# A change to a kernel

A Trainium2 kernel in Tile. Each change is traced through the code before it is run; then its result is given, and at the end why.

## The inputs

From the reference program:

~~~python
D_MODEL = 1024
BATCH = 1
SEQ = 512
DEPTH = 1
MIX_WIDTH = D_MODEL
MLSTM_WIDTH = MIX_WIDTH // 2
MLSTM_HEADS = 4
MLSTM_HEAD_DIM = MLSTM_WIDTH // MLSTM_HEADS
MLSTM_CHUNK = 128
MLSTM_M_INIT = -1e30
HYENA_WIDTH = MIX_WIDTH - MLSTM_WIDTH
HYENA_GROUPS = 4
HYENA_GROUP_DIM = HYENA_WIDTH // HYENA_GROUPS
HYENA_ORDER = 2
HYENA_DIRS = 2
HYENA_BANDS = 16
HYENA_EMB_DIM = 1 + 2 * HYENA_BANDS
HYENA_FILTER_HIDDEN = 64
HYENA_WINDOW_SHIFT = 0.05
HYENA_SLOW_DECAY = -math.log(1e-2) / 1.5
HYENA_FAST_DECAY = -math.log(1e-2) / 0.3
SHORT_CONV = 3
N_GATE_COLS = 4 * MLSTM_HEADS
PROJ_COLS = 4 * MLSTM_WIDTH + N_GATE_COLS + (HYENA_ORDER + 1) * HYENA_WIDTH
N_EXPERTS = 16
EC_CAPACITY_FACTOR = 2
EXPERT_FF = 2 * D_MODEL
RMS_EPS = 1e-6
kernel_name = 'hybrid_mlstm_hyena_ec_moe_encoder'
~~~

The reference program's inputs, by name, type and shape:

~~~text
x: float32 [1, 512, 1024]
c: float32 [1, 1024]
w_ada: float32 [1, 1024, 6144]
b_ada: float32 [1, 6144]
g_mix: float32 [1, 1024]
w_in: float32 [1, 1024, 3600]
b_in: float32 [1, 3600]
conv_qk_w: float32 [1, 3, 1024]
conv_qk_b: float32 [1, 1024]
mlstm_norm_g: float32 [1, 512]
conv_hy_w: float32 [1, 3, 1536]
conv_hy_b: float32 [1, 1536]
hy_w1: float32 [1, 33, 64]
hy_b1: float32 [1, 64]
hy_w2: float32 [1, 64, 64]
hy_b2: float32 [1, 64]
hy_w3: float32 [1, 64, 2048]
hy_freq: float32 [1, 64]
hy_deltas: float32 [1, 2048]
hy_bias: float32 [1, 2, 512]
hyena_norm_g: float32 [1, 512]
w_out: float32 [1, 1024, 1024]
g_ffn: float32 [1, 1024]
w_router: float32 [1, 1024, 16]
w_gate: float32 [1, 16, 1024, 2048]
w_up: float32 [1, 16, 1024, 2048]
w_down: float32 [1, 16, 2048, 1024]
g_final: float32 [1024]
~~~

## The kernel

This version passes the check below. Parts that the changes do not touch are left out, as marked.

~~~python
import math
import numpy as np
import concourse.bass as bass
import concourse.tile as tile
from concourse import mybir
F32 = mybir.dt.float32
F32R = mybir.dt.float32r
I32 = mybir.dt.int32
AF = mybir.ActivationFunctionType
OP = mybir.AluOpType
AX = mybir.AxisListType
PSUM = bass.MemoryType.PSUM
DRAM = bass.MemoryType.DRAM
S = 512
D = 1024
KT = D // 128
NT = S // 128
H = 4
E = 16
CAP = 64
FF = 2048
EPS = 1e-6
PRIO = 400
TC = {"schedule_with_timeline_sim": True}
MAGIC = 12582912.0
# ... lines 26 to 28 left out
def shape_constants():
    f = np.arange(128)
    i = np.arange(128)
    th = np.pi * (2 * f + 1) / 1024.0
    mats = []
    for r in range(4):
        ang = np.outer(4 * i + r, th)
        mats += [np.cos(ang), np.sin(ang)]
    mats += [m.T for m in mats]
    dft = np.ascontiguousarray(np.stack(mats, 1)).reshape(128, 16 * 128).astype(np.float32)
    t = np.linspace(0.0, 1.0, S, dtype=np.float32)
    w = (np.float32(2.0 * math.pi) * np.arange(S, dtype=np.float32)) / np.float32(S)
    bands = np.linspace(1e-4, 15, 16, dtype=np.float32)
    bw = (bands[None, :] * w[:, None]).astype(np.float32)
    z = np.concatenate([t[:, None], np.cos(bw), -np.sin(bw)], axis=1).astype(np.float32)
    order = np.concatenate([np.arange(r, S, 4) for r in range(4)])
    zt = np.ascontiguousarray(z[order].T)
    negt = np.ascontiguousarray((-t[order]).reshape(4, 128).T)
    ident = np.eye(128, dtype=np.float32)
    iota = np.broadcast_to(-1.0 - np.arange(64, dtype=np.float32), (128, 64))
    sel16 = np.zeros((128, 16), np.float32)
    for g in range(4):
        for e in range(16):
            sel16[32 * g + e, e] = 1.0
    cst = np.concatenate([ident, iota, sel16, negt], axis=1).astype(np.float32)
    selg = np.zeros((128, 128), np.float32)
    for g, q in GATES:
        for h in range(4):
# ... lines 57 to 63 stand in the diff
    f = np.float32
    hyp = np.zeros((128, H_END), f)
# ... lines 66 to 73 stand in the diff
    par[:, :C_SG] = k["cst"]
    par[:, C_SG:C_CT] = k["selg"]
    b_in = v["b_in"][0]
    rows = [v["g_mix"][0], b_in[0:1024], b_in[1536:2048], b_in[2064:3600], v["conv_qk_w"][0], v["conv_qk_b"][0],
            v["conv_hy_w"][0], v["conv_hy_b"][0], v["mlstm_norm_g"][0], v["hyena_norm_g"][0], v["g_ffn"][0]]
    hyp[:, H_VR:H_VR + 128] = np.concatenate([r.reshape(-1, 128) for r in rows], 0)
    par[:, C_CT:C_CT + 8] = v["c"][0].reshape(128, 8)
    w_in = v["w_in"][0].reshape(8, 128, 3600).transpose(1, 0, 2)
    for g, q in GATES:
        par[q:q + 4, C_GB] = b_in[2048 + 4 * g:2052 + 4 * g]
    wr = np.zeros((128, 8, 32), f)
    wr[:, :, 0:16] = v["w_router"][0].reshape(8, 128, 16).transpose(1, 0, 2)
    par[:, C_WR:C_WR + 256] = wr.reshape(128, 256)
    return {"dft": k["dft"], "hyp": hyp, "par": par, "wg": w_in[:, :, 2048:2064].reshape(128, 128)}
# ... lines 88 to 98 stand in the diff
def body(tc, a, out, dbg=None):
    nc = tc.nc
    pe, act, dve, pool, sp = nc.tensor, nc.scalar, nc.vector, nc.gpsimd, nc.sync
    from contextlib import ExitStack
    with ExitStack() as ctx:
        cp = ctx.enter_context(tc.tile_pool(name="c", bufs=1))
        bp = ctx.enter_context(tc.tile_pool(name="b", bufs=1))
        pp = ctx.enter_context(tc.tile_pool(name="p", bufs=1, space=PSUM))
        dp = ctx.enter_context(tc.tile_pool(name="d", bufs=1, space=DRAM))
# ... lines 108 to 111 left out
        def slot8(tag, dt=F32, n=2048):
            return bp.tile([128, 2064 if tag == "k" else 2048], dt, name=nm(tag), tag=tag, bufs=SLOTS[tag])[:, 0:n]
        def half(dt=F32):
            return bp.tile([128, 1024], dt, name=nm("w"), tag="w", bufs=4)
        def half2(dt=F32, n=2):
            return half(dt).rearrange("p (a c) -> p a c", a=n)
        def t2(tag, p=128, n=512, dt=F32):
            return bp.tile([p, 516 if tag == "M" else n], dt, name=nm(tag), tag=tag, bufs=TEMPS[tag])[:, 0:n]
        def small(n, p=128, tag="s_", bufs=4):
            return bp.tile([p, n], F32, name=nm(tag), tag=tag, bufs=bufs)
        def bank(tag):
            return pp.tile([128, 512], F32, name=nm("ps"), tag=tag, bufs=BANKS[tag])
        pinned = [False]
        def pin(ins):
            return tc.keep_in_program_order(ins) if pinned[0] else ins
        def mm(o, l, r, start=True, stop=True):
            return pin(pe.matmul(o, l, r, start=start, stop=stop))
        def mm3(o, l, r, start=True, stop=True):
            mm(o, l[0], r[0], start=start, stop=False)
            mm(o, l[0], r[1], start=False, stop=False)
            mm(o, l[1], r[0], start=False, stop=stop)
        def q4(t):
# ... lines 134 to 140 stand in the diff
            act.dma_start(dlt, a["hy_deltas"].rearrange("o (r c) -> (o r) c", c=512))
            par = cp.tile([128, C_END], F32, name="par")
            act.dma_start(par, a["par"])
            w3 = slot8("l")
            for q in range(2):
                sp.dma_start(w3[64 * q:64 * q + 64, :], a["hy_w3"][0])
            dftm = slot8("d")
            sp.dma_start(dftm, a["dft"])
        def load_x(tag):
            r = []
            for i in range(2):
                t = slot8(tag)
                sp.dma_start(t.rearrange("p (a c) -> p a c", a=2),
# ... lines 154 to 156 left out
        ident = par[:, C_ID:C_ID + 128]
        iota = par[:, C_IO:C_IO + 64]
        sel16 = par[:, C_S16:C_S16 + 16]
        negt = par[:, C_NT:C_NT + 4]
        selg = par[0:32, C_SG:C_SG + 128]
        cT, gb = par[:, C_CT:C_CT + 8], par[:, C_GB:C_GB + 1]
# ... lines 163 to 166 left out
        def transpose(o, i):
            k = i.shape[0]
            pin(pe.transpose(o, i, ident[0:k, 0:k]))
        def split(v, hi, lo, eng=None):
            act.copy(hi, v)
            (eng or dve).tensor_tensor(lo, v, hi.bitcast(F32), op=OP.subtract)
        _k = {}
# ... lines 174 to 236 stand in the diff
        dve.tensor_copy(sel4[0:4, 512:1024], dlt)
        dve.tensor_tensor(sel4[0:4, 1024:1536], dlt, sel4[0:4, 512:1024].bitcast(F32), op=OP.subtract)
        dab = slot8("s")
        for b in (2, 3, 0, 1):
            ps = bank("S")
            for n in (512, 1024):
                mm(ps, sel4[0:4, b * 128:(b + 1) * 128], sel4[0:4, n:n + 512], start=(n == 512), stop=(n == 1024))
            act.activation(dab[:, b * 512:(b + 1) * 512], ps, AF.Abs)
        vps = bank("S")
        transpose(vps[:, 0:128], hyp[:, H_VR:H_VR + 128])
        vcol = cp.tile([128, 128], F32, name="vcol")
# ... lines 248 to 250 left out
        hcols = cp.tile([128, 8], F32, name="hcols")
        dve.tensor_scalar(hcols[:, 0:4], vcol[:, VB_O:VB_O + 4], 0.5, None, op0=OP.mult)
        dve.tensor_scalar(hcols[:, 4:8], vcol[:, VG_M:VG_M + 4], 0.5, None, op0=OP.mult)
        def spectrum(Xc, Xs, uc, us, scale=None):
            def pair(u, cs, r, ops):
                p0, p2 = bank("S"), bank("S")
                mm(p2, dft(0, r + 2, cs), u[:, r + 2, :])
                mm(p0, dft(0, r, cs), u[:, r, :])
                f2 = t2("H")
                if scale is None:
                    act.copy(f2, p2)
                else:
                    act.mul(f2, p2, scale)
                o = [t2("H")] if len(ops) > 1 else []
                for v, op in zip(o + [f2], ops):
                    if scale is None:
                        dve.tensor_tensor(v, p0, f2, op=op)
                    else:
                        dve.scalar_tensor_tensor(v, p0, scale, f2, op0=OP.mult, op1=op)
                return o + [f2]
            both, add, sub = (OP.add, OP.subtract), (OP.add,), (OP.subtract,)
            def put(X, terms):
                for m, p, q, op in terms:
                    ew("spectra").tensor_tensor(X[:, m], p, q, op=op)
            ac, bc = pair(uc, 0, 0, both)
            cc, dc = pair(uc, 0, 1, both) if uc is us else pair(uc, 0, 1, add) + pair(us, 0, 1, sub)
            put(Xc, ((0, ac, cc, OP.add), (2, ac, cc, OP.subtract)))
            cs_, ds = pair(us, 1, 1, both) if uc is us else pair(us, 1, 1, add) + pair(uc, 1, 1, sub)
            put(Xc, ((1, bc, ds, OP.subtract), (3, bc, ds, OP.add)))
            as_, bs = pair(us, 1, 0, both)
            put(Xs, ((0, as_, cs_, OP.add), (2, as_, cs_, OP.subtract),
                     (1, bs, dc, OP.add), (3, bs, dc, OP.subtract)))
        KF = {}
        kfd = dp.tile([2, 128, 2048], F32, name="kfd")
        for o in (1, 0):
            plus, minus = q4(slot8("s")), q4(slot8("s"))
            for q in range(4):
                hs = []
                for d in range(2):
                    bs = slice((2 * o + d) * 512, (2 * o + d + 1) * 512)
# ... lines 291 to 299 stand in the diff
                ew("filters").tensor_tensor(minus[:, q, :], hs[0], hs[1], op=OP.subtract)
                if q == 0:
                    hb = t2("I", 1, 512)
                    pool.dma_start(hb, a["hy_bias"][0, o:o + 1, :])
                    dve.tensor_tensor(plus[0:1, 0, :], plus[0:1, 0, :], hb, op=OP.add)
            Kc, Ks = q4(slot8("k")), q4(slot8("k"))
            spectrum(Kc, Ks, plus, minus, 1.0 / 512)
            KF[o] = Kc, Ks
            if o == 1:
                for n, t in enumerate((Kc, Ks)):
                    sp.dma_start(kfd[n], t.rearrange("p a c -> p (a c)"))
        w_ada = a["w_ada"][0].rearrange("(p k) c -> p k c", k=8)
# ... lines 312 to 317 stand in the diff
                    sp.dma_start(w, w_ada[:, k, 0:2048])
                    w = [w[:, 0:1024], w[:, 1024:2048]]
                else:
                    w = [half(), half()]
# ... lines 322 to 330 stand in the diff
            for j in range(4):
                pool.dma_start(m[32 * j:32 * j + 32, :],
                               a["b_ada"][0:1, (4 * g + j) * 512:(4 * g + j + 1) * 512].to_broadcast([32, 512]))
            dve.tensor_tensor(m, ps, m, op=OP.add)
            ada_m.append(m)
            yield
        def ada_cols(o, m, js):
            ps = bank("R")
# ... lines 339 to 341 left out
            for n, j in enumerate(js):
                dve.tensor_copy(o[:, n, :].rearrange("p (j s) -> p j s", j=2), v[:, j:j + 2, :, 0])
        mod1 = cp.tile([128, 2, 8], F32, name="mod1")
        A1 = cp.tile([128, 8], F32, name="A1")
        hh, hl = [], []
        hT = []
# ... lines 348 to 354 stand in the diff
            for i in range(4):
                dve.tensor_scalar(xt[i], xt[i], rs[:, i:i + 1], None, op0=OP.mult)
            for _ in ada(0):
                pass
            ada_cols(mod1, ada_m[0], (0, 2))
            dve.scalar_tensor_tensor(A1, mod1[:, 1, :], 1.0, vcol[:, VG_MIX:VG_MIX + 8], op0=OP.add, op1=OP.mult)
            hh, hl = [slot8("a", F32R), slot8("a", F32R)], [slot8("a", F32R), slot8("a", F32R)]
            for k in range(8):
                ps = bank("R")
                for i in range(4):
                    transpose(ps[:, i * 128:(i + 1) * 128], xt[i][:, k * 128:(k + 1) * 128])
                v = t2("I")
                act.activation(v, ps, AF.Identity, bias=mod1[:, 0, k:k + 1], scale=A1[:, k:k + 1])
                hi, lo = (t[k // 4][:, (k % 4) * 512:(k % 4 + 1) * 512] for t in (hh, hl))
                dve.tensor_copy(hi, v)
                ew("tokens").tensor_tensor(lo, v, hi.bitcast(F32), op=OP.subtract)
                hT.append((hi, lo))
        scr = dp.tile([2, 1024], F32, name="scr")
        mod2 = cp.tile([128, 2, 8], F32, name="mod2")
        def later():
            for n, j_mod, j_gate in ((0, 2, 0), (1, 0, 2)):
                yield from ada(n + 1)
# ... lines 377 to 382 left out
        w_in = a["w_in"][0].rearrange("(k p) c -> p k c", p=128)
        Q, K, V, O, X1, X2, Z = 0, 512, 1024, 1536, 2064, 2576, 3088
        starts = {"Z": Z, "Q": Q, "K": K, "V": V, "X1": X1, "X2": X2, "O": O}
        halves = [(starts[n], g) for n in ORDER if n in starts for g in range(2)]
        ready, last_in = [], [None]
        def prep():
            if not halves:
                return
            c0, g = halves.pop(0)
            with first(PRIO):
                wh, wl = (slot8(t, F32R).rearrange("p (k c) -> p k c", k=8) for t in "hl")
                for t in (0, 4):
                    w = half2(n=4)
                    last_in[0] = sp.dma_start(w, w_in[:, t:t + 4, c0 + 256 * g:c0 + 256 * g + 256]).ins
                    split(w, wh[:, t:t + 4], wl[:, t:t + 4], ew("w_in"))
            ready.append((c0, wh, wl))
        def in_chunk(c0, done, tokens=False):
            for g in range(2):
# ... lines 401 to 403 left out
                assert at == c0
# ... lines 405 to 452 left out
        def long_conv(u, o):
# ... lines 454 to 465 left out
                    ew("products").tensor_tensor(o_, p, q, op=OP.mult)
                ew("products").tensor_tensor(c, t[0], t[1], op=OP.subtract)
                ew("products").tensor_tensor(s, t[2], s, op=OP.add)
            def put(terms):
                for o_, p, q, op in terms:
                    ew("folds").tensor_tensor(o_, p, q, op=op)
# ... lines 472 to 478 left out
            ds, bs = fold(Xs)
# ... lines 480 to 482 left out
        at = {}
# ... lines 484 to 486 left out
        def gates():
# ... lines 488 to 499 left out
            gt, gB, gC, gD = t2("M"), t2("M"), t2("M"), t2("M")
# ... lines 501 to 550 left out
        def cm_row(n):
            d = n % 2
            c0, dg = t2("M"), t2("M")
# ... lines 554 to 558 left out
        def weights():
            return bp.tile([128, 1280], F32, name=nm("pt"), tag="pt", bufs=2)
        def stage(h, rows):
            pts = [weights() for _ in range(2)]
            for si in range(4):
# ... lines 564 to 566 left out
                for d in range(2):
# ... lines 568 to 574 left out
                    if n > 128:
                        act.activation(v[:, off.start - rg.start:off.stop - rg.start], cmb[:, off], AF.Exp, bias=bias,
                                       scale=-1.0)
# ... lines 578 to 640 left out
                ew("norm").tensor_tensor(z2[:, r], z2[:, r], zrs[:, 4 * r:4 * r + 4].unsqueeze(2).to_broadcast([128, 4, 128]),
                                   op=OP.mult)
# ... lines 643 to 651 left out
                ew("mix").tensor_tensor(mixT[4 + c][1], v, mixT[4 + c][0].bitcast(F32), op=OP.subtract)
# ... lines 653 to 663 left out
        for _ in rest:
# ... lines 665 to 667 left out
        gt2 = cp.tile([128, 512], F32, name="gt2")
        for q in range(2):
            act.dma_start(gt2[64 * q:64 * q + 64, :], scr[1:2, q * 512:(q + 1) * 512].to_broadcast([64, 512]))
        ps = bank("R")
# ... lines 672 to 676 left out
        dve.tensor_tensor(wra, wr, A2.unsqueeze(2).to_broadcast([128, 8, 32]), op=OP.mult)
        w_out = a["w_out"][0].rearrange("(k p) c -> p k c", p=128)
# ... lines 679 to 692 left out
        xt = load_x("a")
        gt1 = [t2("I"), t2("I")]
        for q in range(2):
            act.dma_start(gt1[q], scr[0:1, q * 512:(q + 1) * 512].to_broadcast([128, 512]))
        def out_proj(i, q):
            ps = bank("P")
            cs_ = slice(q * 512, (q + 1) * 512)
            for n, k in enumerate((4, 5, 6, 7, 0, 1, 2, 3)):
                yield n
                mm3(ps, [t[:, i * 128:(i + 1) * 128] for t in mixT[k]], wo[q, k], start=(k == 4), stop=(k == 3))
            t = t2("H")
            dve.tensor_tensor(t, ps, gt1[q], op=OP.mult)
            dve.tensor_tensor(xt[i][:, cs_], xt[i][:, cs_], t, op=OP.add)
        mixh, mixl = slot8("s", F32R), slot8("s", F32R)
        for h in range(4):
            mixT[h] = tuple(t[:, h * 512:(h + 1) * 512] for t in (mixh, mixl))
        xn2 = [slot8("h"), slot8("h")]
        xn2 = [xn2[i // 2][:, (i % 2) * 1024:(i % 2 + 1) * 1024] for i in range(4)]
        aff = cp.tile([128, 4, 16], F32, name="aff")
        trg = t2("M", dt=F32R)
        tri, geq = trg[:, 0:129], trg[:, 136:264].rearrange("p (i a e) -> p i a e", i=4, a=2)
        tmp = t2("I", n=128)
        pool.affine_select(out=tmp, in_=one.to_broadcast([128, 128]), pattern=[[1, 128]], compare_op=OP.is_ge, fill=0.0,
                           base=0, channel_multiplier=-1)
        dve.tensor_copy(tri[:, 0:128], tmp)
        dve.tensor_copy(tri[:, 128:129], one)
        lg4 = {}
        lgb = bank("R")
        def turned(i, q):
            ps = bank("S")
            for k in range(4):
                transpose(ps[:, k * 128:(k + 1) * 128], xt[i][:, (4 * q + k) * 128:(4 * q + k + 1) * 128])
            v = t2("V")
            if q and i == 3:
                act.copy(v[:, 0:256], ps[:, 0:256])
                dve.tensor_copy(v[:, 256:512], ps[:, 256:512])
            else:
                act.copy(v, ps)
            yield
            if i == 3:
                for k in range(4):
                    mm(lgb[:, 48:64], v[:, k * 128:(k + 1) * 128], wra[:, 4 * q + k, 0:16],
                       start=(q == 0 and k == 0), stop=(q == 1 and k == 3))
            else:
                if q == 0:
                    lg4[i] = bank("R")
                for k in range(4):
                    mm(lg4[i][32 * k:32 * k + 32, 0:128], wra[:, 4 * q + k, :], v[:, k * 128:(k + 1) * 128],
                       start=(q == 0), stop=(q == 1))
                if q:
                    lgs = t2("M", n=128)
                    act.copy(lgs, lg4[i][:, 0:128])
                    yield
                    mm(lgb[:, 16 * i:16 * i + 16], lgs, sel16)
# ... lines 747 to 761 stand in the diff
            dve.tensor_reduce(out=mx, in_=lg, axis=AX.X, op=OP.max, negate=True)
            af = aff[:, i, :]
            act.activation(af, lg, AF.Exp, bias=mx, accum_out=sm)
            dve.reciprocal(sm, sm)
            dve.tensor_scalar(af, af, sm, None, op0=OP.mult)
# ... lines 767 to 782 stand in the diff
        todo = []
        early = [out_proj(*st) for st in STEPS[:EARLY]]
        for g in early:
            for n in g:
                if n == 7:
                    break
        head_out(3)
        for m, st in enumerate(STEPS):
            for n in [7] if m < EARLY else out_proj(*st):
                for t in todo:
                    if t[1] and t[1][0] == n:
                        t[1].pop(0)
                        next(t[0], None)
            if m < EARLY:
                next(early[m], None)
# ... lines 798 to 800 left out
            todo.append((turned(*st), list(FOLLOW)))
        if dbg:
            dbg("mixh", [t.bitcast(F32) for t, _ in mixT])
            dbg("mixl", [t.bitcast(F32) for _, t in mixT])
        for t in todo:
            for _ in t[0]:
                pass
# ... lines 808 to 824 stand in the diff
        dve.tensor_tensor(geq[:, :, 1], aff, tiles(least[:, 0:16]), op=OP.is_equal)
        rank = bank("R")
        mm(rank[:, 0:128], tri[:, 0:128], geq.rearrange("p i a e -> p (i a e)"), stop=False)
# ... lines 828 to 858 stand in the diff
                t = [slot8(tag)]
            o = []
            nk = src.shape[1] // len(t)
            for n, v in enumerate(t):
# ... lines 863 to 870 stand in the diff
                o += [v[:, m:m + 512] for m in range(0, v.shape[1], 512)]
            return o
        gfin = [t2("M"), t2("M")]
        part = cp.tile([128, len(LAST), 4], F32, name="part")
        for q in range(2):
            act.dma_start(gfin[q], a["g_final"].rearrange("(o c) -> o c", o=1)[:, q * 512:(q + 1) * 512]
                          .to_broadcast([128, 512]))
        def gather(xsT, oh, banks):
            for k in range(8):
                if k % (4 // banks) == 0:
                    ps = bank("S")
                m = k % (4 // banks)
                v = ps[:, m * 128:(m + 1) * 128]
                for i in range(4):
                    mm(v, xn2[i][:, k * 128:(k + 1) * 128], oh[:, i].rearrange("p q s -> p (q s)"),
# ... lines 886 to 888 left out
                else:
                    act.activation(xsT[:, k, :], v, AF.Identity, bias=mod2[:, 0, k:k + 1], scale=A2[:, k:k + 1])
                yield
        xs2 = slot8("x").rearrange("p (a k s) -> p a k s", a=2, k=8)
        for e in range(E):
# ... lines 894 to 902 stand in the diff
                for _ in range(LEAD if e == 0 else 8):
                    next(gathered)
            es = slice((e % 2) * 64, (e % 2) * 64 + 64)
            gu = [bank(t) for t in "PPRR"]
            for k in range(8):
                next(gathered, None)
                wgt, wut = (ring(w[e, :, k, :].rearrange("p (n c) -> p n c", n=2)) for w in (w_gate, w_up))
                for j in range(4):
                    mm(gu[j][0:64, :], xsT[:, k, es], wgt[j], start=(k == 0), stop=(k == 7))
                    mm(gu[j][64:128, :], xsT[:, k, es], wut[j], start=(k == 0), stop=(k == 7))
            pinned[0] = False
            hidT = [t2("M").rearrange("p (f s) -> p f s", f=8) for _ in range(2)]
            for j in range(4):
                gs = t2("I")
                if j % 2:
                    dve.tensor_copy(gs, gu[j])
                else:
                    act.copy(gs, gu[j])
                ps = bank("S")
# ... lines 922 to 924 left out
                sg = t2("I")[:, 0:256].rearrange("p (q s) -> p q s", q=4)
                act.activation(sg, pv[:, :, 0, :], AF.Silu)
                dve.tensor_tensor(hidT[j // 2][:, j % 2 * 4:j % 2 * 4 + 4, :], pv[:, :, 1, :], sg, op=OP.mult)
            o2 = t2("H").rearrange("p (a q s) -> p a q s", a=4, q=2)
            for q in range(2):
                pool.tensor_copy(o2[:, :, q, :], oh[:, :, e % 2, :])
            ps = bank("S")
            for i in range(4):
                transpose(ps[:, i * 128:(i + 1) * 128], o2[:, i].rearrange("p q s -> p (q s)"))
            ohT = t2("H", dt=F32R)
            act.copy(ohT, ps)
            after = None
            xv = [v.rearrange("p (a c) -> p a c", a=2) for v in xt]
            for b, (c0, h) in enumerate(LAST if e == E - 1 else ((0, 512),)):
                ctx2 = ctx.enter_context(ExitStack())
                dn = bank("R")
                kn = 1024 // h
                cols = w_down[e].rearrange("p k (a c) -> p k a c", a=2)[:, :, :, c0:c0 + h]
                for g in range(16 // kn):
                    if after and g == 16 // kn - 1:
                        ctx2.enter_context(tc.issue_after(after))
# ... lines 946 to 952 stand in the diff
                            o = (2 * k + q) * h
                            mm(dn[64 * q:64 * q + 64, 0:h], hidT[f // 8][:, f % 8, :], wd[o // 512][:, o % 512:o % 512 + h],
                               start=(f == 0), stop=(f == 15))
# ... lines 956 to 966 stand in the diff
                            ps = bank("S")
                            mm(ps, ohT[:, i * 128:(i + 1) * 128], ys[q])
                            dve.scalar_tensor_tensor(xv[i][:, q], ps, aff[:, i, e:e + 1], xv[i][:, q], op0=OP.mult,
                                                     op1=OP.add)
# ... lines 971 to 1001 stand in the diff
def kernel(**inputs):
    import concourse.bacc as bacc
    from concourse.bass_utils import run_bass_kernel_spmd
    nc = bacc.Bacc("TRN2", target_bir_lowering=False, num_devices=1)
    data = {n: np.ascontiguousarray(inputs[n]) for n in _INS}
    data.update(packed(data))
    arrays, args = {}, {}
    for n, v in data.items():
        arrays[f"in_{n}_dram"] = v
        args[n] = nc.dram_tensor(f"in_{n}_dram", v.shape, mybir.dt.from_np(v.dtype), kind="ExternalInput").ap()
    out = nc.dram_tensor("out_0_dram", (1, S, D), F32, kind="ExternalOutput").ap()
# ... lines 1013 to 1016 left out
~~~

## The check

Each version is built for the chip and then run in the instruction-level simulator with its race detector on. The run must end, and the outputs must be finite and agree with the reference within bounds. A version can fail by a data race, a semaphore race, a deadlock, NaN or inf, wrong values, a read of memory that it has not written, or a refusal by the build. The simulator fills memory that was never written with NaN and refuses most reads of bytes that still belong to an earlier tile. Tile gives a tile its slot at its first write; tiles of one tag take their slots in the order in which the code first writes them, while other ready work may be reordered; a deadlock over slots is found when the kernel is built.

## Change 1, to the kernel above

~~~diff
--- before.py
+++ after.py
@@ -57,7 +57,7 @@
             selg[4 * g + h:32:16, q + h] = 1.0
     return {"dft": dft, "cst": np.ascontiguousarray(cst), "zt": zt, "selg": selg}
 C_ID, C_IO, C_S16, C_NT, C_SG, C_CT, C_GB, C_WR, C_END = 0, 128, 192, 208, 212, 340, 348, 349, 605
-H_ZT, H_W1, H_W2, H_B, H_VR, H_END = 0, 512, 576, 704, 707, 835
+H_ZT, H_W1, H_W2, H_B, H_VR, H_END = 0, 512, 576, 640, 643, 771
 GATES = ((0, 0), (1, 64), (2, 32), (3, 96))
 def packed(v):
     k = shape_constants()
@@ -66,8 +66,7 @@
     hyp[0:33, H_ZT:H_ZT + 512] = k["zt"]
     hyp[0:33, H_W1:H_W1 + 64] = v["hy_w1"][0]
     for h in (0, 64):
-        for g in (0, 64):
-            hyp[h:h + 64, H_W2 + g:H_W2 + g + 64] = v["hy_w2"][0]
+        hyp[h:h + 64, H_W2:H_W2 + 64] = v["hy_w2"][0]
         for j, n in enumerate(("hy_b1", "hy_b2", "hy_freq")):
             hyp[h:h + 64, H_B + j] = v[n][0]
     par = np.zeros((128, C_END), f)
@@ -88,11 +87,21 @@
 SLOTS = {"h": 2, "l": 2, "s": 4, "k": 3, "a": 4, "x": 2, "d": 1}
 TEMPS = {"H": 4, "I": 3, "V": 2, "M": 5}
 BANKS = {"P": 3, "S": 2, "R": 3}
-SHARE = {"spectra": "vvpvvpvp", "products": "vvpvvp", "folds": "vvvvvvvppvppvvpv", "norm": "pvpv", "w3": "pppv", "filters": "p", "tokens": "vpvv", "w_in": "vp", "w_out": "vppp", "mix": "ppvv"}
-ORDER = "Z C0 G K X1 I0 Q V C1 H0 H1 X2 I1 H2 O H3".split()
+SHARE = {"spectra": "vvvvvppp", "products": "vvpvvp", "folds": "vvvvvvvvvvppvvpv", "norm": "vppvpppv", "w3": "pppvvpvv", "filters": "p", "tokens": "vpvvvvvv", "w_in": "vp", "w_out": "ppppvppp", "mix": "pvpv"}
+ADA = ("pppppppp", "pddddppp", "ddddpppp")
+ORDER = "Z C0 K X1 G I0 Q V C1 H0 H1 X2 I1 H2 O H3".split()
 STEPS = ((0, 0), (1, 0), (0, 1), (1, 1), (2, 0), (2, 1), (3, 0), (3, 1))
 EARLY = 2
-LEAD = 1
+LEAD = 0
+FIN = ()
+HEAD = 3
+CUT = 416
+PARTS = (2, 2)
+W3A = 0
+SQA = 1
+PL = 15000
+PX = 9000
+PF = 12000
 FOLLOW = (3, 3, 5, 8, 0)
 LAST = ((0, 256), (256, 128), (384, 128))
 RING = "pawkslskdkalwxss"
@@ -134,7 +143,10 @@
             return t.rearrange("p (a c) -> p a c", a=4)
         def first(offset):
             return tc.high_priority(offset=offset)
-        with first(9000):
+        one = cp.tile([128, 1], F32, name="one")
+        pool.memset(one, 1.0)
+        with first(PL):
+            act.activation(small(1), one, AF.Sin)
             hyp = slot8("h")
             sp.dma_start(hyp[:, 0:H_END], a["hyp"])
             dlt = hyp[0:4, 1024:1536]
@@ -174,63 +186,66 @@
         def ew(site):
             n = _k[site] = _k.get(site, -1) + 1
             return pool if SHARE[site][n % len(SHARE[site])] == "p" else dve
-        epsc = cp.tile([128, 1], F32, name="epsc")
-        pool.memset(epsc, EPS)
-        one = cp.tile([128, 1], F32, name="one")
-        pool.memset(one, 1.0)
-        def rstd(o, ss, n, tag="rs"):
+        def rstd_steps(o, v, ss, scale, eps, tag="rs"):
             w = ss.shape[-1]
-            v, y, q = small(w, tag=tag), small(w, tag=tag), small(w, tag=tag)
-            dve.tensor_scalar(v, ss, 1.0 / n, EPS, op0=OP.mult, op1=OP.add)
-            dve.tensor_scalar(y.bitcast(I32), v.bitcast(I32), -0.5, float(0x5f3759df), op0=OP.mult, op1=OP.add)
-            dve.tensor_scalar(v, v, -0.5, None, op0=OP.mult)
+            y, q = small(w, tag=tag), small(w, tag=tag)
+            if isinstance(eps, float):
+                yield dve.tensor_scalar(v, ss, scale, eps, op0=OP.mult, op1=OP.add)
+            else:
+                yield dve.scalar_tensor_tensor(v, ss, scale, eps, op0=OP.mult, op1=OP.add)
+            yield dve.tensor_scalar(y.bitcast(I32), v.bitcast(I32), -0.5, float(0x5f3759df), op0=OP.mult, op1=OP.add)
+            yield dve.tensor_scalar(v, v, -0.5, None, op0=OP.mult)
             for i in range(3):
                 if w == 1:
-                    dve.scalar_tensor_tensor(q, y, v, y, op0=OP.mult, op1=OP.mult)
+                    yield dve.scalar_tensor_tensor(q, y, v, y, op0=OP.mult, op1=OP.mult)
                 else:
-                    dve.tensor_tensor(q, y, y, op=OP.mult)
-                    dve.tensor_tensor(q, q, v, op=OP.mult)
-                dve.scalar_tensor_tensor(o if i == 2 else y, q, 1.5, y, op0=OP.add, op1=OP.mult)
+                    yield dve.tensor_tensor(q, y, y, op=OP.mult)
+                    yield dve.tensor_tensor(q, q, v, op=OP.mult)
+                yield dve.scalar_tensor_tensor(o if i == 2 else y, q, 1.5, y, op0=OP.add, op1=OP.mult)
+        def rstd(o, ss, n, tag="rs"):
+            for _ in rstd_steps(o, small(ss.shape[-1], tag=tag), ss, 1.0 / n, EPS, tag):
+                pass
         def sumsq(p2, src, tag):
             for q in range(2):
                 j = bank(tag)
                 act.activation(j, src[:, q * 512:(q + 1) * 512], AF.Square, accum_out=p2[:, q:q + 1])
-        with first(9000):
+        with first(PX):
             xt = load_x("x")
-        hcol = hyp[:, H_B:H_B + 3]
-        hid = None
-        for l in range(2):
-            n = 256 * (l + 1)
-            ar = t2("H", 128, n)
-            for q in range(2):
+        with first(PF):
+            hcol = hyp[:, H_B:H_B + 3]
+            hid, sins = None, []
+            for l in range(2):
                 ps = bank("S")
-                if l == 0:
-                    r, c = slice(64 * q, 64 * q + 64), slice(0, 256)
-                    mm(ps[r, c], hyp[0:33, H_W1:H_W1 + 64], hyp[0:33, 256 * q:256 * q + 256])
-                else:
-                    r, c = slice(0, 128), slice(256 * q, 256 * q + 256)
+                for q in range(2):
                     h = slice(64 * q, 64 * q + 64)
-                    mm(ps[r, c], hyp[h, H_W2:H_W2 + 128], hid[h, :])
-                dve.tensor_scalar(ar[r, c], ps[r, c], hcol[r, l:l + 1], hcol[r, 2:3], op0=OP.add, op1=OP.mult)
-            kk = t2("H", 128, n)
-            dve.tensor_scalar(kk, ar, 1.0 / (2 * math.pi), MAGIC, op0=OP.mult, op1=OP.add)
-            dve.tensor_scalar(kk, kk, MAGIC, None, op0=OP.subtract)
-            c1 = 6.28125
-            c2 = float(np.float32(math.floor((2 * math.pi - c1) * 2 ** 23) / 2 ** 23))
-            c3 = 2 * math.pi - c1 - c2
-            for c in (c1, c2, c3):
-                dve.scalar_tensor_tensor(ar, kk, -c, ar, op0=OP.mult, op1=OP.add)
-            dve.tensor_scalar(ar, ar, 3.1415925, -3.1415925, op0=OP.min, op1=OP.max)
-            hid = t2("H", 128, n)
-            act.activation(hid, ar, AF.Sin)
-        hidp = t2("H", dt=F32R)
-        dve.tensor_copy(hidp, hid)
-        dve.tensor_tensor(hidp[64:128], hid[64:128], hidp[64:128].bitcast(F32), op=OP.subtract)
-        w3h, w3l = slot8("s", F32R), slot8("l", F32R)
-        for b in (2, 3, 0, 1):
-            bs = slice(b * 512, (b + 1) * 512)
-            act.copy(w3h[:, bs], w3[:, bs])
-            ew("w3").tensor_tensor(w3l[0:64, bs], w3[0:64, bs], w3h[0:64, bs].bitcast(F32), op=OP.subtract)
+                    if l == 0:
+                        mm(ps[h, 0:256], hyp[0:33, H_W1:H_W1 + 64], hyp[0:33, 256 * q:256 * q + 256])
+                    else:
+                        mm(ps[h, 0:256], hyp[h, H_W2:H_W2 + 64], hid[h, :])
+                ar, kk = t2("H", n=256), t2("H", n=256)
+                dve.tensor_scalar(ar, ps[:, 0:256], hcol[:, l:l + 1], hcol[:, 2:3], op0=OP.add, op1=OP.mult)
+                dve.tensor_scalar(kk, ar, 1.0 / (2 * math.pi), MAGIC, op0=OP.mult, op1=OP.add)
+                dve.tensor_scalar(kk, kk, MAGIC, None, op0=OP.subtract)
+                c1 = 6.28125
+                c2 = float(np.float32(math.floor((2 * math.pi - c1) * 2 ** 23) / 2 ** 23))
+                c3 = 2 * math.pi - c1 - c2
+                for c in (c1, c2, c3):
+                    dve.scalar_tensor_tensor(ar, kk, -c, ar, op0=OP.mult, op1=OP.add)
+                dve.tensor_scalar(ar, ar, 3.1415925, -3.1415925, op0=OP.min, op1=OP.max)
+                hid = t2("H", n=256)
+                sins.append(act.activation(hid, ar, AF.Sin).ins)
+            hidp = t2("H", dt=F32R)
+            his = [slice(64 * q, 64 * q + 64) for q in range(2)]
+            for q, lo in enumerate(his[::-1]):
+                hi, c = his[q], slice(256 * q, 256 * q + 256)
+                dve.tensor_copy(hidp[hi, c], hid[hi, :])
+                dve.tensor_tensor(hidp[lo, c], hid[hi, :], hidp[hi, c].bitcast(F32), op=OP.subtract)
+            w3h, w3l = slot8("s", F32R), slot8("l", F32R)
+            for b in (2, 3, 0, 1):
+                bs = slice(b * 512, (b + 1) * 512)
+                with tc.issue_after(sins[W3A]):
+                    act.copy(w3h[:, bs], w3[:, bs])
+                ew("w3").tensor_tensor(w3l[:, bs], w3[:, bs], w3h[:, bs].bitcast(F32), op=OP.subtract)
         sel4 = slot8("h", F32R)
         dve.tensor_copy(sel4[0:4, 0:512].rearrange("p (b m) -> p b m", b=4),
                         ident[0:4, 0:4].unsqueeze(2).to_broadcast([4, 4, 128]))
@@ -291,9 +306,10 @@
                     qs = slice(q * 128, (q + 1) * 128)
                     ps = bank("P")
                     mm(ps, hidp[:, qs], w3h[:, bs], stop=False)
-                    mm(ps, hidp[0:64, qs], w3l[0:64, bs], start=False)
+                    mm(ps, hidp[his[q // 2], qs], w3l[his[q // 2], bs], start=False)
                     wn = t2("M")
-                    act.activation(wn, dab[:, bs], AF.Exp, scale=negt[:, q:q + 1])
+                    with tc.issue_after(sins[1]):
+                        act.activation(wn, dab[:, bs], AF.Exp, scale=negt[:, q:q + 1])
                     dve.scalar_tensor_tensor(wn, wn, 0.05, ps, op0=OP.add, op1=OP.mult)
                     hs.append(wn)
                 ew("filters").tensor_tensor(plus[:, q, :], hs[0], hs[1], op=OP.add)
@@ -312,6 +328,7 @@
         ada_m = []
         def ada(g):
             ps = bank("R")
+            run, begun = None, False
             for k in range(8):
                 if g == 0 and k % 2:
                     w = slot8("a")
@@ -322,9 +339,19 @@
                     for n in range(2):
                         c0 = g * 2048 + n * 1024
                         sp.dma_start(w[n], w_ada[:, k, c0:c0 + 1024])
-                for j in range(4):
-                    mm(ps[32 * j:32 * j + 32, :], cT[:, k:k + 1].to_broadcast([128, 32]),
-                       w[j // 2][:, (j % 2) * 512:(j % 2 + 1) * 512], start=(k == 0), stop=(k == 7))
+                ck = cT[:, k:k + 1]
+                if ADA[g][k] == "d":
+                    for n in range(2):
+                        if run is None:
+                            act.mul(w[n], w[n], ck)
+                        else:
+                            dve.scalar_tensor_tensor(w[n], w[n], ck, run[n], op0=OP.mult, op1=OP.add)
+                    run, ck = w, one
+                if ADA[g][k] == "p" or "d" not in ADA[g][k + 1:]:
+                    for j in range(4):
+                        mm(ps[32 * j:32 * j + 32, :], ck.to_broadcast([128, 32]),
+                           w[j // 2][:, (j % 2) * 512:(j % 2 + 1) * 512], start=not begun, stop=(k == 7))
+                    begun = True
                 if k < 7:
                     yield
             m = t2("I")
@@ -348,7 +375,8 @@
         with first(2000):
             p8, ss, rs = small(8, tag="p8", bufs=1), small(4, tag="x4", bufs=2), small(4, tag="x4", bufs=2)
             for i in range(4):
-                sumsq(p8[:, 2 * i:2 * i + 2], xt[i], "R")
+                with tc.issue_after(sins[SQA]):
+                    sumsq(p8[:, 2 * i:2 * i + 2], xt[i], "R")
             p8 = p8.rearrange("p (i q) -> p i q", q=2)
             dve.tensor_tensor(ss, p8[:, :, 0], p8[:, :, 1], op=OP.add)
             rstd(rs, ss, D, tag="r4")
@@ -747,15 +775,16 @@
             if q:
                 yield from affinity(i, rows[i])
                 if i == 1:
-                    top64(c1[:, 0:64], w0)
+                    top64(w1[0:16, 0:64], w0)
                 elif i == 3:
-                    top64(best, c1)
+                    top64(top2, w1[:, 0:160])
             yield
         def affinity(i, o):
-            p2, ss, rs = small(2, tag="p2"), small(1, tag="ss"), small(1, tag="rq")
+            p2, m, rs = small(2, tag="p2"), small(1, tag="ss"), small(1, tag="rq")
             sumsq(p2, xt[i], "P")
-            dve.tensor_tensor(ss, p2[:, 0:1], p2[:, 1:2], op=OP.add)
-            rstd(rs, ss, D)
+            dve.tensor_scalar(p2[:, 0:1], p2[:, 0:1], 1.0 / D, EPS, op0=OP.mult, op1=OP.add)
+            for _ in rstd_steps(rs, m, p2[:, 1:2], 1.0 / D, p2[:, 0:1]):
+                pass
             lg = small(16, tag="lg", bufs=2)
             dve.scalar_tensor_tensor(lg, lgb[:, 16 * i:16 * i + 16], rs, lb, op0=OP.mult, op1=OP.add)
             mx, sm = small(1, tag="mx"), small(1, tag="mx")
@@ -767,16 +796,20 @@
             yield
             ps = bank("R")
             transpose(ps[0:16, 0:128], af)
-            dve.tensor_copy(o, ps[0:16, 0:128])
+            n = 0
+            for v in o:
+                dve.tensor_copy(v, ps[0:16, n:n + v.shape[1]])
+                n += v.shape[1]
             pool.tensor_tensor(xn2[i], xt[i], rs.to_broadcast([128, 1024]), op=OP.mult)
         def top64(o, v):
             for r in range(0, CAP, 8):
                 dve.max(out=o[:, r:r + 8], in_=v)
-                if r + 8 < CAP or o is not best:
+                if r + 8 < CAP:
                     dve.match_replace(out=v, in_to_replace=o[:, r:r + 8], in_values=v, imm_value=-1.0)
-        w0, w1 = t2("M", 16, 256), t2("M", 16, 384)
-        c1, best = w1[:, 0:320], w1[:, 320:384]
-        rows = (w0[:, 0:128], w0[:, 128:256], c1[:, 64:192], c1[:, 192:320])
+        w0, w1 = t2("M", 16, 256), t2("M", 48, 352)
+        pool.memset(w1[:, 0:160], 0.0)
+        top2, turn, best = w1[:, 160:224], w1[0:16, 224:288], w1[0:16, 288:352]
+        rows = ([w0[:, 0:128]], [w0[:, 128:256]], [w1[0:16, 64:160], w1[32:48, 0:32]], [w1[32:48, 32:160]])
         for h in range(3):
             head_out(h)
         pinned[0] = True
@@ -808,17 +841,18 @@
         pinned[0] = False
         if dbg:
             dbg("x1", xt)
-        need = small(1, 16, tag="mx")
+        dve.tensor_copy(turn, top2[32:48, ::-1])
+        dve.tensor_tensor(best, top2[0:16, :], turn, op=OP.max)
+        last, need = small(1, 16, tag="mx"), small(1, 16, tag="mx")
+        dve.tensor_reduce(out=last, in_=best, axis=AX.X, op=OP.min)
         gt = small(64, 16, tag="gt", bufs=1)
-        dve.tensor_scalar(gt, best, best[:, 63:64], None, op0=OP.is_gt)
+        dve.tensor_scalar(gt, best, last, None, op0=OP.is_gt)
         dve.tensor_reduce(out=need, in_=gt, axis=AX.X, op=OP.add)
-        dve.tensor_scalar(need, need, -1.0, float(CAP), op0=OP.mult, op1=OP.add)
+        dve.tensor_scalar(need, need, float(CAP), None, op0=OP.subtract)
+        dneed = bp.tile([16, 16], F32R, name="dneed")
+        dve.tensor_scalar(dneed, ident[0:16, 0:16], need, None, op0=OP.mult)
         least = bank("R")
-        transpose(least[:, 0:16], best[:, 63:64].to_broadcast([16, 128]))
-        ps = bank("S")
-        transpose(ps[:, 0:16], need.to_broadcast([16, 128]))
-        tb = small(16, tag="tb", bufs=1)
-        act.copy(tb, ps[:, 0:16])
+        transpose(least[:, 0:16], last.to_broadcast([16, 128]))
         def tiles(v):
             return v.unsqueeze(1).to_broadcast([128, 4, 16])
         dve.tensor_tensor(geq[:, :, 0], aff, tiles(least[:, 0:16]), op=OP.is_ge)
@@ -828,31 +862,33 @@
         for j in range(3):
             mm(rank[:, 32 * j + 32:128], tri[:, 128:129].to_broadcast([128, 128]),
                geq[:, j].rearrange("p a e -> p (a e)").unsqueeze(1).to_broadcast([128, 3 - j, 32]),
-               start=False, stop=(j == 2))
+               start=False, stop=False)
         rv = rank[:, 0:128].rearrange("p (i a e) -> p i a e", i=4, a=2)
+        mm(rv[:, :, 1], tri[0:16, 128:129].to_broadcast([16, 128]), dneed.unsqueeze(1).to_broadcast([16, 4, 16]),
+           start=False, stop=True)
         ge, eq = (geq[:, :, a].bitcast(F32) for a in range(2))
-        over = small(64, tag="ov", bufs=1).rearrange("p (i e) -> p i e", i=4)
+        rge, take, late = (small(64, tag="ov", bufs=3).rearrange("p (i e) -> p i e", i=4) for _ in range(3))
+        act.copy(rge, rv[:, :, 0])
         slot = cp.tile([128, 4, 16], F32, name="slot")
-        dve.tensor_tensor(over, rv[:, :, 1], tiles(tb), op=OP.subtract)
-        dve.scalar_tensor_tensor(slot, over, 0.0, rv[:, :, 0], op0=OP.max, op1=OP.subtract)
-        dve.scalar_tensor_tensor(over, over, 0.0, eq, op0=OP.is_gt, op1=OP.mult)
-        dve.tensor_tensor(over, ge, over, op=OP.subtract)
-        dve.tensor_tensor(slot, slot, over, op=OP.mult)
+        dve.scalar_tensor_tensor(late, rv[:, :, 1], 0.0, eq, op0=OP.is_gt, op1=OP.mult)
+        dve.tensor_tensor(take, ge, late, op=OP.subtract)
+        dve.scalar_tensor_tensor(slot, rv[:, :, 1], 0.0, rge, op0=OP.max, op1=OP.subtract)
+        dve.tensor_tensor(slot, slot, take, op=OP.mult)
         if dbg:
             dbg("slot", [slot.rearrange("p a e -> p (a e)"), aff.rearrange("p a e -> p (a e)")])
         w_gate = a["w_gate"][0].rearrange("e (k p) f -> e p k f", p=128)
         w_up = a["w_up"][0].rearrange("e (k p) f -> e p k f", p=128)
         w_down = a["w_down"][0].rearrange("e (k p) c -> e p k c", p=128)
-        io4 = iota.unsqueeze(1).to_broadcast([128, 4, 64])
+        io2 = iota.unsqueeze(1).to_broadcast([128, 2, 64])
         _r = [0]
-        def ring(src):
+        def ring(src, parts=1):
             tag = RING[_r[0] % len(RING)]
             _r[0] += 1
             if _r[0] <= len(RING):
                 with tc.issue_after(last_in[0]):
-                    return load(tag, src)
-            return load(tag, src)
-        def load(tag, src):
+                    return load(tag, src, parts)
+            return load(tag, src, parts)
+        def load(tag, src, parts):
             if tag in "wp":
                 t = [half() if tag == "w" else weights()[:, 0:1024] for _ in range(2)]
             else:
@@ -863,8 +899,9 @@
                 s = src[:, n * nk:(n + 1) * nk]
                 if len(s.shape) == 4:
                     v = v.rearrange("p (k a c) -> p k a c", k=nk, a=2)
-                    for q in range(2):
-                        sp.dma_start(v[:, :, q], s[:, :, q])
+                    for m in range(0, nk, nk // parts):
+                        for q in range(2):
+                            sp.dma_start(v[:, m:m + nk // parts, q], s[:, m:m + nk // parts, q])
                 else:
                     sp.dma_start(v.rearrange("p (k c) -> p k c", k=nk), s)
             for v in t:
@@ -894,9 +931,9 @@
             gathered = iter(())
             if e % 2 == 0:
                 oh = t2("M").rearrange("p (a q s) -> p a q s", a=4, q=2)
-                for q in range(2):
-                    dve.tensor_tensor(oh[:, :, q, :], io4,
-                                      slot[:, :, e + q].unsqueeze(2).to_broadcast([128, 4, 64]), op=OP.is_equal)
+                for i in range(4):
+                    dve.tensor_tensor(oh[:, i], io2, slot[:, i, e:e + 2].unsqueeze(2).to_broadcast([128, 2, 64]),
+                                      op=OP.is_equal)
                 xsT = xs2[:, (e // 2) % 2]
                 gathered = gather(xsT, oh, 1 if e else 4)
                 pinned[0] = e == 0
@@ -946,7 +983,7 @@
                     if h == 512:
                         wd = ring(w_down[e, :, g * kn:(g + 1) * kn, :])
                     else:
-                        wd = ring(cols[:, g * kn:(g + 1) * kn])
+                        wd = ring(cols[:, g * kn:(g + 1) * kn], PARTS[g] if b == len(LAST) - 1 else 1)
                     for k in range(kn):
                         f = g * kn + k
                         for q in range(2):
@@ -956,11 +993,13 @@
                 ctx2.close()
                 y = t2("H", n=h)
                 dve.tensor_tensor(y, dn[:, 0:h], gt2[:, c0:c0 + h], op=OP.mult)
-                ys = [t2("V", n=h, dt=F32R) for _ in range(2)]
-                for q in range(2):
-                    hi, lo = slice(64 * q, 64 * q + 64), slice(64 - 64 * q, 128 - 64 * q)
-                    act.copy(ys[q][hi], y[hi])
-                    dve.tensor_tensor(ys[q][lo], y[hi], ys[q][hi].bitcast(F32), op=OP.subtract)
+                final = e == E - 1 and b == len(LAST) - 1
+                if not final:
+                    ys = [t2("V", n=h, dt=F32R) for _ in range(2)]
+                    for q in range(2):
+                        hi, lo = slice(64 * q, 64 * q + 64), slice(64 - 64 * q, 128 - 64 * q)
+                        act.copy(ys[q][hi], y[hi])
+                        dve.tensor_tensor(ys[q][lo], y[hi], ys[q][hi].bitcast(F32), op=OP.subtract)
                 for i in range(4):
                     if e < E - 1:
                         for q in range(2):
@@ -971,31 +1010,37 @@
                         continue
                     ps = bank("SP"[i % 2])
                     for q in range(2):
-                        after = mm(ps[:, q * h:(q + 1) * h], ohT[:, i * 128:(i + 1) * 128], ys[q]).ins
+                        if final:
+                            r = slice(64 * q, 64 * q + 64)
+                            mm(ps[:, q * h:(q + 1) * h], ohT[r, i * 128:(i + 1) * 128].bitcast(F32), y[r, :])
+                        else:
+                            after = mm(ps[:, q * h:(q + 1) * h], ohT[:, i * 128:(i + 1) * 128], ys[q]).ins
                     v = xv[i][:, :, c0:c0 + h]
-                    dve.scalar_tensor_tensor(v, ps[:, 0:2 * h].rearrange("p (a c) -> p a c", a=2), aff[:, i, e:e + 1], v,
-                                             op0=OP.mult, op1=OP.add)
+                    dve.scalar_tensor_tensor(v, ps[:, 0:2 * h].rearrange("p (a c) -> p a c", a=2), aff[:, i, e:e + 1],
+                                                   v, op0=OP.mult, op1=OP.add)
                     junk = t2("H", n=2 * h).rearrange("p (a c) -> p a c", a=2)
                     act.activation(junk, v, AF.Square, accum_out=part[:, b, i:i + 1])
-                    if b < len(LAST) - 1:
-                        for q in range(2):
-                            pool.tensor_tensor(v[:, q], v[:, q], gfin[q][:, c0:c0 + h], op=OP.mult)
-                for g in range(2 if b else 0):
-                    dve.tensor_tensor(part[:, 0, 2 * g:2 * g + 2], part[:, 0, 2 * g:2 * g + 2],
-                                      part[:, b, 2 * g:2 * g + 2], op=OP.add)
-        rs2 = [small(2, tag="x2", bufs=2) for _ in range(2)]
-        for g in range(2):
-            rstd(rs2[g], part[:, 0, 2 * g:2 * g + 2], D)
-        c0, h = LAST[-1]
+                    for q in range(2):
+                        (dve if final and q and i in FIN else pool).tensor_tensor(v[:, q], v[:, q], gfin[q][:, c0:c0 + h], op=OP.mult)
+                if e == E - 1 and not final:
+                    if b:
+                        dve.tensor_tensor(part[:, 0], part[:, 0], part[:, b], op=OP.add)
+                    if b == len(LAST) - 2:
+                        dve.tensor_scalar(part[:, 0], part[:, 0], 1.0 / D, EPS, op0=OP.mult, op1=OP.add)
+        rs2 = cp.tile([128, 4], F32, name="rs2")
+        chains = []
+        for g in (slice(0, 1), slice(1, 4)):
+            m = small(g.stop - g.start, tag="fm", bufs=2)
+            chains.append(rstd_steps(rs2[:, g], m, part[:, len(LAST) - 1, g], 1.0 / D, part[:, 0, g]))
+        for n in [0] * HEAD + [1, 0] * 12 + [1] * 12:
+            ins = next(chains[n], None)
+            if ins:
+                tc.keep_in_program_order(ins)
         for i in range(4):
-            rs = rs2[i // 2]
-            v = xv[i]
-            for q in range(2):
-                dve.scalar_tensor_tensor(v[:, q, c0:], v[:, q, c0:], rs[:, i % 2:i % 2 + 1], gfin[q][:, c0:], op0=OP.mult,
-                                         op1=OP.mult)
-            act.activation(v[:, 0, 0:c0], v[:, 0, 0:c0], AF.Copy, scale=rs[:, i % 2:i % 2 + 1])
-            dve.tensor_scalar(v[:, 1, 0:c0], v[:, 1, 0:c0], rs[:, i % 2:i % 2 + 1], None, op0=OP.mult)
-            sp.dma_start(out[0, i * 128:(i + 1) * 128, :], xt[i])
+            rs, v = rs2[:, i:i + 1], xt[i]
+            act.activation(v[:, 0:CUT], v[:, 0:CUT], AF.Copy, scale=rs)
+            dve.tensor_scalar(v[:, CUT:], v[:, CUT:], rs, None, op0=OP.mult)
+            sp.dma_start(out[0, i * 128:(i + 1) * 128, :], v)
 _INS = ['x', 'c', 'w_ada', 'b_ada', 'g_mix', 'w_in', 'b_in', 'conv_qk_w', 'conv_qk_b', 'mlstm_norm_g',
         'conv_hy_w', 'conv_hy_b', 'hy_w1', 'hy_b1', 'hy_w2', 'hy_b2', 'hy_w3', 'hy_freq', 'hy_deltas', 'hy_bias',
         'hyena_norm_g', 'w_out', 'g_ffn', 'w_router', 'w_gate', 'w_up', 'w_down', 'g_final']
~~~

### Trace

1. Hunks in order.
   - `H_B`, `H_VR` and `H_END` shrink; `hyp` holds one copy of `hy_w2` per 64 rows.
   - `SHARE`, `ADA`, `ORDER`, `LEAD=0` and other constants change.
   - `one` moves up, `epsc` goes, and a `Sin` writes a `small(1)`.
   - `rstd` becomes the generator `rstd_steps`. The filter MLP uses one "S" bank per layer; `hidp` and `w3l` are laid out anew.
   - The filter matmul takes `his[q // 2]`; `issue_after` is added on ACT.
   - `ada` may pre-sum weights in tag "w".
   - `affinity`, `top64` and `w1` `[48, 352]` in tag "M" change; the best 64 come from a merge.
   - `need` is folded into `rank` through `dneed`; `ring` and `load` take `parts`; `oh` is built per `i`.
   - The last block multiplies `ohT` by `y` directly in fp32; the final norm is rewritten.

2. `hyp` layout. `H_W2`=576 plus 64 gives 640, three bias columns give 643, and 128 more give 771. `dlt` starts at column 1024 of the same tile, so nothing overlaps. `packed` writes `hyp[h:h+64, 576:640]` for both halves, and layer 1 reads `hyp[h, H_W2:H_W2 + 64]`. Closed.

3. `one` is set by `pool.memset(one, 1.0)` before the `Sin` reads it. No printed line uses `epsc` after the change; the left-out lines cannot be checked.

4. Is every byte of `hidp` written before `hidp[:, qs]`? For q=0, `hi`=rows 0:64, `lo`=64:128, columns 0:256: both are written. For q=1, `hi`=64:128, `lo`=0:64, columns 256:512: both are written. Filter q=0,1 reads `his[0]`, and q=2,3 reads `his[1]`, which hold the high parts. `w3l` is now written on all 128 rows, and `w3` was loaded in both halves. The sum is hi·w3h + lo·w3h + hi·w3l, so the values hold.

5. Slots of "H" (4): `ar`, `kk`, `hid`, `ar`, `kk`, `hid`, `hidp`. The fifth takes the first `kk`, dead after the last `scalar_tensor_tensor` of its layer; the sixth takes the first `ar`, dead after the `Sin`; the seventh takes the first `hid`, dead after the layer-1 matmuls. No cycle.

6. Layer 1 places two matmuls in one bank: q=0 has K rows 0:64 and output partitions 0:64; q=1 has K rows 64:128 and output partitions 64:128. These are different row tiles in one bank, though different quadrants. The Trainium skill's page "PSUM — Partial Sum Buffer" gives a measured collision per bank × quadrant, and different quadrants ran clean there for pairs of engines. AWS's sentence on row tiles, as quoted there, speaks of the whole bank. The removed code called `bank("S")` once per q, so the two row tiles had separate banks. This place stays doubtful, not certain.

7. `ada`. g=1 "pddddppp": k=0 matmul with `start=True`; k=1 `act.mul`; k=2..4 accumulate into the new `w`; at k=4 no later "d" remains, so the matmul with `one` runs; k=5,6,7 follow, stop at 7. g=2 starts at k=3. g=0 is unchanged. Tag "w" has 4 slots: `run` holds two while the next pair or a `prep` pair takes two; `prep` frees its pair after `split`, which does not depend on `run`. It moves.

8. `rstd_steps`. w=1 yields 9 instructions, w=3 yields 12. The loop gives chain 0 3+12=15 calls and chain 1 24; both finish. "rs" has four slots for two `y`, `q` pairs, first written in the order y0, q0, y1, q1. `part[:, 0]` is summed and scaled at b=1 only, and `part[:, 2]` enters as `ss`. Right total.

9. `affinity`: `p2[:, 0:1]` becomes ss0/D+EPS and the step adds ss1/D. Rows: row 2 is 96+32 wide, row 3 is 128, and `w1[0:16, 0:64]` takes the first best 64, so each group has 160 values. Partitions 16..31 are zero from the memset, so `dve.max` over 48 partitions reads written bytes. `w1` now takes its "M" slot at the memset, before `w0`; `trg`, `w1`, `w0` and `lgs` make four of five, with `head_out` not printed.

10. Merge: `turn` is group two reversed, brought to partitions 0:16; the elementwise max of a descending and an ascending list is the top 64 set. `last` is its minimum. `need` is count−64, so adding it to the equality rank equals the old subtraction of 64−count. `dneed` is a diagonal with ones as the stationary operand, and lands in `rv[:, :, 1]` with `start=False` after the whole 128 columns were opened. Each of the two `scalar_tensor_tensor` lines has one PSUM input, since `rge` was copied out. Legal.

11. `LEAD=0`: `next(gathered, None)` stands before the matmuls of the same k, so `xsT[:, k]` is written first at k=0, 3 and 7. `parts`=2 with nk=8 or 4 covers 0..nk in two steps. `oh[:, i]` is `[128, 2, 64]` against `io2`. All match.

12. The last block, e=15, b=2, h=128. `ps = bank("SP"[i % 2])` is allocated once per i. Then for q=0: `r`=0:64, `ps[:, 0:128]`; for q=1: `r`=64:128, `ps[:, 128:256]`. `ohT[r, ...]` gives M=128, so both write partitions 0:128, all four quadrants, of one bank. Does the arithmetic hold? `o2` carries the one-hot in both halves, so yes.

13. Does anything order those two writes beyond the queue? They sit in different row groups (rows 0–63, and 64–127). The Trainium skill's page "TensorE: Matmul & The Clock Gate" states that such matmuls run concurrently, starting about 4 ns apart. The PSUM page states that two TensorE writes from different row tiles of one tiling mode into one bank × quadrant raise the collision at four or more fp32 columns; here there are 128. Tile gives two TensorE instructions on one tile queue order only, which does not cover row tiles. The old line used all 128 rows of `ohT` with `ys[q]`, one full row tile, and had no such pair. No semaphore or other instruction stands between q=0 and q=1.

14. After that, the `Square`, the Pool multiply and the final scale follow tracked dependencies on `v`; `CUT`=416 splits 1024 columns fully, and `rs2` is written whole.

15. Weighing: values, slots and operands close. What remains is step 13, present on every i of the last block, with step 6 as a weaker relative. If the checker models row tiles, the forecast is a PSUM bank conflict; if it orders all matmuls by queue, the version would finish with right values. The facts favour the conflict.

Verdict before the run: it fails with a data race (chance of passing: 45 in 100).

### Result

The version failed with a data race.

~~~text
PsumBankConflict: PSUM bank conflict (core 0): PE WRITE(ps1740_7801) and the earlier PE WRITE(ps1740_7801) both use PSUM bank 0, partitions 0-31, and nothing orders them: the earlier instruction is PE instruction #3776 and engine PE is only synchronized with PE instructions through #3775. PSUM collision: two Tensor Engine matmuls from different row tiles (stationary operands at SBUF partitions 0 and 64, tiling mode 64x128) write the same PSUM bank quadrant (partitions 0-127 and 0-127) without ordering. The PE array runs different row tiles of one tiling mode concurrently; on trn2 this is NRT error 1004 (PSUM_COLLISION) at 4 or more fp32 columns per matmul and silently wrong sums at 1-2 columns.
Prior Instruction I-7802 :  PE Matmult wait:S[DVE_49]>=920 out=[dt.float32@ps1740_7801_set:[[512, 128], [1, 128]]] in=[dt.float32@H1739_7799_set:[[128, 64], [1, 128]], dt.float32@H1704_7585_set:[[512, 64], [1, 128]]] start_tensor_calc=True stop_tensor_calc=True tile_size=(64, 128) tile_position=(0, 0) 
Current Instruction I-7803 :  PE Matmult out=[dt.float32@ps1740_7801_set+128:[[512, 128], [1, 128]]] in=[dt.float32@H1739_7799_set+8192:[[128, 64], [1, 128]], dt.float32@H1704_7585_set+32768:[[512, 64], [1, 128]]] start_tensor_calc=True stop_tensor_calc=True tile_size=(64, 128) tile_position=(64, 0)  update:S[PE_49]+=2
~~~

## Trying a fix

Step 13 found this fault. I-7802 and I-7803 are the q=0 and q=1 matmuls into `ps1740_7801`, at tile_position (0, 0) and (64, 0), the second at element offset +128. A repair must give each row tile its own PSUM tile; that keeps the direct fp32 product.

~~~diff
--- before.py
+++ after.py
@@ -1009,14 +1009,20 @@
                                                      op1=OP.add)
                         continue
-                    ps = bank("SP"[i % 2])
+                    pb = [bank(t) for t in ("SP" if final else "SP"[i % 2])]
+                    ps = pb[0]
                     for q in range(2):
                         if final:
                             r = slice(64 * q, 64 * q + 64)
-                            mm(ps[:, q * h:(q + 1) * h], ohT[r, i * 128:(i + 1) * 128].bitcast(F32), y[r, :])
+                            mm(pb[q][:, 0:h], ohT[r, i * 128:(i + 1) * 128].bitcast(F32), y[r, :])
                         else:
                             after = mm(ps[:, q * h:(q + 1) * h], ohT[:, i * 128:(i + 1) * 128], ys[q]).ins
                     v = xv[i][:, :, c0:c0 + h]
-                    dve.scalar_tensor_tensor(v, ps[:, 0:2 * h].rearrange("p (a c) -> p a c", a=2), aff[:, i, e:e + 1],
-                                                   v, op0=OP.mult, op1=OP.add)
+                    if final:
+                        for q in range(2):
+                            dve.scalar_tensor_tensor(v[:, q], pb[q][:, 0:h], aff[:, i, e:e + 1], v[:, q], op0=OP.mult,
+                                                     op1=OP.add)
+                    else:
+                        dve.scalar_tensor_tensor(v, ps[:, 0:2 * h].rearrange("p (a c) -> p a c", a=2), aff[:, i, e:e + 1],
+                                                 v, op0=OP.mult, op1=OP.add)
                     junk = t2("H", n=2 * h).rearrange("p (a c) -> p a c", a=2)
                     act.activation(junk, v, AF.Square, accum_out=part[:, b, i:i + 1])
~~~

In the last block rows 0:64 write only "S" banks and rows 64:128 only "P" banks, so the pair never meets in one bank. Reuse of a bank waits for the DVE read. The block holds at most two "S" and three "P" banks, and each is freed by its own read, so no slot cycle should arise. Both halves of `v` are written before `Square`. The remaining risk is a later fault in the final norm that this error hid. Chance of passing: 89 in 100.

The patched version passed the check.

The patched version passed, so the check finds no conflict left and no later fault; it was not run on a chip. The patch cures the fault: in the final block the q=0 products go to "S" banks and the q=1 products to "P" banks, and the direct fp32 product stays. It gives up the single add over both halves, now two per `i`, and takes two banks per `i`. Separate PSUM tiles are not the only repair, though the text before the run says a repair must use them: a q=1 matmul that waits for the completion of the q=0 matmul would also be ordered.

## Why change 1 failed

The rule that decides the case stands in the message and in the Trainium skill's page "PSUM — Partial Sum Buffer": two TensorE writes from different row tiles of one tiling mode into one bank × quadrant collide. Disjoint columns do not help. Before the change, each of these matmuls took all 128 rows of `ohT`, hence one row tile. A chip would meet this fault too: the page measures error 1004 from four fp32 columns, and here there are 128.

The trace in hindsight. The forecast of a data race was right, though it left 45 in 100 for a pass. Steps 12 and 13 decided it, and they hold. Recounted: `H_END` is 643 + 128 = 771; chain 0 needs 9 of its 15 calls and chain 1 needs 12 of 24; each group in `w1` has 160 values.

Step 15's doubt whether the checker models row tiles is settled: it does. Step 6's pair, in different quadrants of one bank, was not reported, and the patched version still has it and passed. That settles it for the check alone, not for a chip, since AWS's sentence on row tiles names the whole bank. Steps 3 and 9 left `epsc` and `head_out` to unprinted lines; the pass shows no fault there.

To carry over. Where two matmuls come from different row tiles of one tiling mode, as when a change splits one full-height matmul into two whose operands start at SBUF partitions 0 and 64, check whether both outputs reach the same PSUM bank and quadrant with no wait between them; queue order and disjoint columns do not separate row tiles.
